# A change to a kernel

A Trainium2 kernel in raw Bass. Each change is traced through the code before it is run; then its result is given, and at the end why.

## The inputs

From the reference program:

~~~python
D_MODEL = 1024
BATCH = 1
SEQ = 128
DEPTH = 2
DEC_BATCH = 1
DEC_SEQ = 256
PAST_LEN = 128
GRID_W = 64
N_EVEN = (DEPTH + 1) // 2
N_ODD = DEPTH // 2
H_RET = 4
RET_DK = 128
RET_DV = 128
RET_W = H_RET * RET_DV
RET_CHUNK = 128
H_DIFF = 4
DIFF_QK = 64
DIFF_V = 128
DIFF_W = H_DIFF * DIFF_V
Q_BLOCK = 128
ROPE_BASE = 10000.0
HY_BANDS = 16
HY_EMB = 1 + 2 * HY_BANDS
HY_FH = 64
HY_DECAY_TARGET = 1e-2
HY_FAST = 0.3
HY_SLOW = 1.5
HY_SHIFT = 0.05
N_EXPERTS = 16
N_GROUPS = 4
TOP_K = 2
D_FF_EXPERT = 512
ALPHA = (2 * DEPTH) ** 0.25
BETA = (8 * DEPTH) ** -0.25
LN_EPS = 1e-5
kernel_name = 'hybrid_retention_diffattn_hyena_moe_diffusion_step'
~~~

The reference program's inputs, by name, type and shape:

~~~text
x_prompt: float32 [1, 128, 1024]
x_sample: float32 [1, 256, 1024]
cache_diff_k: float32 [1, 1, 128, 4, 128]
cache_diff_v: float32 [1, 1, 128, 4, 128]
state_ret_fwd: float32 [1, 1, 4, 128, 128]
state_ret_bwd: float32 [1, 1, 4, 128, 128]
c: float32 [1, 1024]
c_ctx: float32 [1024]
ada_w: float32 [2, 1024, 6144]
ada_b: float32 [2, 6144]
ln_w: float32 [2, 2, 1024]
ln_b: float32 [2, 2, 1024]
ev_w_in: float32 [1, 1024, 3584]
ev_w_out: float32 [1, 1024, 1024]
ret_decay_fwd: float32 [1, 4]
ret_decay_bwd: float32 [1, 4]
ret_gn_w: float32 [1, 512]
diff_lambda: float32 [1, 4, 64]
diff_subln_w: float32 [1, 128]
hy_w_in: float32 [1, 1024, 3072]
hy_conv_w: float32 [1, 3, 3072]
hy_conv_b: float32 [1, 3072]
hy_ffn_w1: float32 [1, 33, 64]
hy_ffn_b1: float32 [1, 64]
hy_ffn_w2: float32 [1, 64, 64]
hy_ffn_b2: float32 [1, 64]
hy_ffn_w3: float32 [1, 64, 2048]
hy_freq: float32 [1, 64]
hy_filter_bias: float32 [1, 1024]
hy_w_out: float32 [1, 1024, 1024]
router_w: float32 [1024, 16]
router_bias: float32 [16]
moe_w_gate: float32 [2, 16, 1024, 512]
moe_w_up: float32 [2, 16, 1024, 512]
moe_w_down: float32 [2, 16, 512, 1024]
~~~

## The kernel

This version passes the check below. Parts that the changes do not touch are left out, as marked.

~~~python
import math
from contextlib import ExitStack
import concourse.bass as bass
from concourse import mybir
import numpy as np
F32 = mybir.dt.float32
I32 = mybir.dt.int32
ACT = mybir.ActivationFunctionType
ALU = mybir.AluOpType
AX = mybir.AxisListType.X
P = 128
D = 1024
KT = D // P
NT = 3
T = NT * P
CTX = P
H = 4
EV_CHUNKS = 7
NE = 16
NG = 4
FT = 4
BLK = 32
HALF = 256
MAX_BLOCKS = NE + 2 * T // BLK
HY_T = 24
FH = 64
EMB = 33
ALPHA = 4 ** 0.25
EPS = 1e-5
LAM_INIT = 0.8 - 0.6 * math.exp(0.0)
QK_SCALE = 64 ** -0.5
BIG = 1e30
ROUND = 1.5 * 2.0 ** 23
TWO_PI_HI = 6.28125
TWO_PI_LO = 2 * math.pi - 6.28125
RING = 6
MOE_RING = 9
CHUNK = 4096
STAGING = RING - 1
ADA_ORDER = [(0, 0), (0, 1), (0, 3), (0, 2), (0, 4), (0, 5), (1, 0), (1, 1), (1, 2), (1, 3), (1, 4), (1, 5)]
COLUMN_PAIRS = [p for p in ADA_ORDER if p[1] not in (2, 5)]
GATE_PAIRS = [p for p in ADA_ORDER if p[1] in (2, 5)]
def pair_chunks(layer, q):
    return [("ada", layer, 2 * q), ("ada", layer, 2 * q + 1)]
def matrix_chunks(name, first, last):
    return [(name, 0, c) for c in range(first, last)]
BEFORE = (pair_chunks(0, 0) + pair_chunks(0, 1) + matrix_chunks("ev_in", 0, 3) + pair_chunks(0, 3) + matrix_chunks("ev_in", 3, 7)
          + pair_chunks(0, 2) + pair_chunks(0, 4) + pair_chunks(0, 5) + matrix_chunks("ev_out", 0, 2))
BETWEEN = (pair_chunks(1, 0) + pair_chunks(1, 1) + pair_chunks(1, 2) + pair_chunks(1, 3) + matrix_chunks("hy_in", 0, 6)
# ... lines 50 to 53 left out
CHUNKS = MOE1 + 3 * NE
def ring_slots():
    slots = [(i + 4) % STAGING for i in range(len(BEFORE))] + [i % MOE_RING for i in range(3 * NE)]
    slots += [(i + 3) % STAGING for i in range(len(BETWEEN) - 5)] + [0, 1, 2, 3, 4] + [i % MOE_RING for i in range(3 * NE)]
    seen = [0] * MOE_RING
    held, full, before = [None] * MOE_RING, [], []
    for n, slot in enumerate(slots):
        seen[slot] += 1
        full.append(16 * seen[slot])
        before.append(held[slot])
        held[slot] = n
    return slots, full, before
SLOT, FULL, PREVIOUS = ring_slots()
K_ID, K_TRI, K_ONE, K_KEYG, K_KEYE, K_WF, K_LEFT, K_J, K_SIDE = 0, 128, 256, 384, 388, 404, 407, 408, 409
K_N = 473
M_RELF, M_RELB, M_MF, M_MB, M_XI, M_XB, M_RC, M_RS, M_DC, M_DS = (
    0, 128, 256, 384, 512, 640, 768, 1024, 1280, 1408)
M_N = 1536
DFT_N = 1280
def constants():
    i = np.arange(P)
    keep = np.zeros((P, K_N))
    keep[:, K_ID:K_ID + P] = np.eye(P)
    keep[:, K_TRI:K_TRI + P] = i[:, None] < i[None, :]
    keep[:, K_ONE:K_ONE + P] = 1
    keep[:, K_KEYG:K_KEYG + NG] = NG - np.arange(NG)
    keep[:, K_KEYE:K_KEYE + NE] = NE - np.arange(NE)
    n_ctx, n_smp = 2 * CTX - 1, 2 * (T - CTX) - 1
    keep[:, K_WF] = np.where(i == 0, 1, 2) / n_ctx
    keep[:, K_WF + 1] = np.where(i == 0, 1, 2) / n_smp
    keep[:, K_WF + 2] = 2 / n_smp
    keep[:, K_LEFT] = P - 1 - i
    keep[:, K_J] = i
    for side in range(2):
        for s in range(BLK):
            keep[[2 * side * BLK + s, (2 * side + 1) * BLK + s], K_SIDE + side * BLK + s] = 1
    mix = np.zeros((P, M_N))
    rel = i[None, :] - i[:, None]
    scale = P ** -0.5
    mix[:, M_RELF:M_RELF + P] = np.maximum(rel, 0)
    mix[:, M_RELB:M_RELB + P] = np.maximum(-rel, 0)
    mix[:, M_MF:M_MF + P] = (rel >= 0) * scale
    mix[:, M_MB:M_MB + P] = (rel <= 0) * scale
    mix[:, M_XI:M_XI + P] = i[None, :] + 1
    mix[:, M_XB:M_XB + P] = P - i[None, :]
    for tile in range(2):
        t = np.arange(tile * P, tile * P + P)
        for width, c0, s0 in ((128, M_RC, M_RS), (64, M_DC, M_DS)):
            quarter = width // 4
            inv = (10000.0 ** (-np.arange(quarter, dtype=np.float32) / quarter)).astype(np.float32)
            for a, pos in enumerate((t // 64, t % 64)):
                ang = (pos[:, None].astype(np.float32) * inv[None, :]).astype(np.float64)
                for two in range(2):
                    at = tile * width + (2 * a + two) * quarter
                    mix[:, c0 + at:c0 + at + quarter] = np.cos(ang)
                    mix[:, s0 + at:s0 + at + quarter] = np.sin(ang) * (1 if two else -1)
    dft = np.zeros((P, DFT_N))
    for n, base, tiles in ((n_ctx, 0, 1), (n_smp, 256, 2)):
# ... lines 112 to 129 left out
def trunk_program(nc, a, out):
    ctx = ExitStack()
    with ctx:
        def sb(name, shape, dt=F32):
            return ctx.enter_context(nc.sbuf_tensor(name, shape, dt))
        def sem(name):
            return ctx.enter_context(nc.semaphore(name))
        ring = sb("ring", [P, RING, CHUNK])
# ... lines 138 to 140 left out
        keep = sb("keep", [P, K_N])
# ... lines 142 to 145 left out
        bank = [ctx.enter_context(nc.psum_tensor(f"bank{i}", [P, 512], F32))[:, :] for i in range(8)]
        slots = nc.dram_tensor("slot_rows", [(MAX_BLOCKS + 2) * BLK, D], F32).ap()
        gates = nc.dram_tensor("gate_rows", [2, 2, 2, D], F32).ap()
        def at(off, *dims, rows=P, src=arena):
            n = math.prod(dims)
            v = src[0:rows, off:off + n]
            if len(dims) == 2:
                return v.rearrange("p (a b) -> p a b", b=dims[1])
            if len(dims) == 3:
                return v.rearrange("p (a b c) -> p a b c", b=dims[1], c=dims[2])
            return v
        top = [0]
        def tiny(*dims, rows=P):
            off = top[0]
            top[0] += math.prod(dims)
            return at(off, *dims, rows=rows, src=small)
        ident = keep[:, K_ID:K_ID + P]
        tri = keep[:, K_TRI:K_TRI + P]
        ones = keep[:, K_ONE:K_ONE + P]
        sides = keep[:, K_SIDE:K_SIDE + 2 * BLK]
        xf = x[:, :, :].rearrange("p t d -> p (t d)")
        hf = hT[:, :, :].rearrange("p k t -> p (k t)")
        router_w = tiny(KT, NE)
        router_b = tiny(NE)
        condT = tiny(KT * 2 + 32)
        modT = tiny(48, 2)
        gn_w = tiny(512)
        lam_in = tiny(4, 64)
        subln = tiny(P)
# ... lines 175 to 191 left out
        QR, KR, VR, GR, QD, KD, VD = range(EV_CHUNKS)
# ... lines 193 to 202 left out
        s_out = at(18432, 2, H, P)
        zeros = at(18432, D, rows=BLK)
        decay_bwd = s1[:, 0]
        qrT = at(0, H, T, src=hf)
        krT = at(1536, H, T, src=hf)
        rope_tmp = at(0, 512, src=xf)
        qxi = at(0, 4, H, P, src=xf)
        kz23 = at(2048, 2, 512, src=xf)
        ck_raw = at(2560, 512, src=xf)
        probs = at(0, 2, 2, 384, src=xf)
        adiff = at(1536, 2, 384, src=xf)
        adT = at(2304, 2, 384, src=xf)
        h_tok = at(0, NT, D)
        slot_in = at(3072, HALF)
        slot_inT = at(3328, 2, 4, BLK)
        gu_rows = at(3584, 512)
        silu_g = at(4096, FT, BLK)
        act_T = at(4224, FT, BLK)
        slot_out = at(4352, HALF)
        SPARE = 7168
        picked = at(8192, NT, 2, D)
        x0T = at(0, KT, T)
        ufT = at(3072, KT, T)
        u_tok = at(6144, NT, 512)
        win = [at(7680, NT, 512), at(0, NT, 512, src=hf)]
        hsd = at(9216, 2, NT, 512)
        spec = at(12288, 2, NT, 512)
        prod = at(15360, 4, 512)
        w3 = [at(12288, 2, 512, rows=FH), at(1536, 2, 512, rows=FH, src=hf)]
        vT = at(15360, 2, T)
        dft = at(17408, DFT_N)
        feat = at(18688, T, rows=EMB)
        arg = at(16384, T, rows=FH)
        turns = at(16768, T, rows=FH)
        sinT = at(19072, T, rows=FH)
        w1 = at(9216, FH, rows=EMB)
        w2 = at(9344, FH, rows=FH)
        xf_rows = hf.rearrange("p (t d) -> p t d", t=NT)
        LN_AT = [(0, at(4096, NT, D)), (14336, None), (3072, xf_rows), (14336, None)]
        R0 = 4608
        def rt(k, *dims):
            return at(R0 + 48 * k, *dims)
# ... lines 245 to 281 left out
        cT_mm, cT_act, cT_dve = sem("cT_mm"), sem("cT_act"), sem("cT_dve")
        mix_mm = [sem("mix_mm0"), sem("mix_mm1")]
        ln_in, ln_var, ln_sd, ln_rstd, ln_nrm, ln_w, x_rdy = [sem(n) for n in (
            "ln_in", "ln_var", "ln_sd", "ln_rstd", "ln_nrm", "ln_w", "x_ready")]
        x_again = sem("x_again")
        rlog_mm, rscore, htok_mm, htok_act = [sem(n) for n in ("rlog_mm", "rscore", "htok_mm", "htok_act")]
        mask_rdy, pos_mm, table_rdy, idx_rdy, zero_rdy, zeroed, scattered, ln_first = [sem(n) for n in (
            "mask_ready", "pos_mm", "table_ready", "idx_ready", "zero_ready", "zeroed", "scattered", "rows_scaled")]
        MS = [{n: sem(f"{n}_{layer}") for n in (
            "row_in", "rowT_mm", "rowT", "gu_mm", "gu_out", "guT_mm", "silu", "act", "down_mm", "slot_evac",
            "slot_stored")} for layer in range(2)]
        fmm, farg, fsin = sem("filter_mm"), sem("filter_arg"), sem("filter_sin")
        hyc_mm, hyc = sem("hycols_mm"), sem("hycols")
        hy_mm, hy_act, hy_dve = sem("hy_mm"), sem("hy_act"), sem("hy_dve")
        taps_in = [sem("taps_in0"), sem("taps_in1")]
        dft_in = sem("dft_in")
        tap_mm, tap_dve, sp_mm, sp_act, ut_mm, ut_act, us_mm, us_dve, inv_mm, inv_dve = [sem(n) for n in (
            "tap_mm", "tap_dve", "spec_mm", "spec_act", "ut_mm", "ut_act", "us_mm", "us_dve", "inv_mm", "inv_dve")]
        lnrow_in = sem("lnrow_in")
# ... lines 301 to 306 left out
        OUT_DMAS = 4
        def cols(w, c):
            return w[:, c * 512:(c + 1) * 512].rearrange("(k p) n -> p k n", p=P)
        def chunk_of(n):
            return BEFORE[n] if n < MOE0 else BETWEEN[n - HYBRID1]
        def chunk_at(*what):
            return BEFORE.index(what) if what in BEFORE else HYBRID1 + BETWEEN.index(what)
        def chunk_src(n):
            name, layer, c = chunk_of(n)
            return cols(a[{"ada": "ada_w", "ev_in": "ev_w_in", "ev_out": "ev_w_out", "hy_in": "hy_w_in", "hy_out": "hy_w_out"}[name]][layer], c)
        def used(n):
            name, layer, c = chunk_of(n)
            if name == "ada":
                return ada_mm, ADA_ORDER.index((layer, c // 2)) + 1
            if name == "ev_in":
                return proj_mm, NT * (c + 1)
            if name == "hy_in":
                return hy_mm, 4 * (c + 1)
            return mix_mm[0 if name == "ev_out" else 1], NT * (c + 1)
        def full(n):
            return ring_full[SLOT[n]], FULL[n]
        def slot_of(n):
            s = SLOT[n]
            return ring[:, s, :] if s < RING else at(SPARE + (s - RING) * CHUNK, CHUNK)
        def slot8(n):
            return slot_of(n).rearrange("p (k n) -> p k n", k=KT)
        def slot4(n):
            return slot_of(n).rearrange("p (k n) -> p k n", k=FT)
        def expert_matrix(sp, layer, e, s, j):
            src = a[("moe_w_gate", "moe_w_up", "moe_w_down")[j]][layer].rearrange("e d f -> (e d) f")
            rows = D if j < 2 else 512
            src = src[bass.ds(e * rows, rows), :].rearrange("(p k) n -> p k n" if j < 2 else "(k p) n -> p k n", p=P)
            dst = slot8(s + j) if j < 2 else slot4(s + j)
            sp.dma_start(dst, src).then_inc(ring_full[SLOT[s + j]], 16)
        block = ctx.enter_context(nc.Block())
        def counter(eng, name, value):
            reg = eng.alloc_register(name)
            eng.reg_mov(reg, value)
            return reg
        def wait_counted(eng, semaphore, reg, step):
            eng.wait_ge(semaphore, reg)
            eng.reg_add(reg, reg, step)
        def ln_rows(pool, n):
            off = LN_AT[n][0]
            l, s = n // 2, n % 2
            g = at(off, 2, D)
            pool.wait_ge(gate_out[n], 64)
            for group in range(2):
                pool.dma_start(g[:, group, :], gates[l, s, group:group + 1, :].to_broadcast([P, D])).then_inc(lnrow_in, 16)
            pool.dma_start(at(off + 2 * D, D), a["ln_w"][l, s:s + 1, :].to_broadcast([P, D])).then_inc(lnrow_in, 16)
            pool.dma_start(at(off + 3 * D, D), a["ln_b"][l, s:s + 1, :].to_broadcast([P, D])).then_inc(lnrow_in, 16)
        def ln_sum(n, t):
            r = LN_AT[n][1]
            return picked[:, t, 0, :] if r is None else r[:, t, :]
        def pool_ln(pool, n):
            b = at(LN_AT[n][0] + 3 * D, D)
            pool.wait_ge(ln_w, n + 1)
            pool.tensor_tensor(x[:, 0, :], ln_sum(n, 0), b, ALU.add).then_inc(x_rdy, 1)
        def pool_gates(pool, n):
            l, q = GATE_PAIRS[n]
            pool.wait_ge(mod_row, ADA_ORDER.index((l, q)) + 1)
            for j in range(4):
                pool.dma_start(gates[l, n % 2, :, j * HALF:j * HALF + HALF],
                               mod_rows[q][j * 32:j * 32 + 2, :]).then_inc(gate_out[n], 16)
        def pool_moe(pool, l):
            S = MS[l]
# ... lines 373 to 383 left out
            def row_quarters(block):
                pool.dma_start(slot_in, slots[bass.ds(block * BLK, BLK), :].rearrange("s (q c) -> (s q) c", q=4)).then_inc(S["row_in"], 16)
            row_quarters(0)
            with pool.Fori(1, blocks + 1) as b:
                pool.wait_ge(S["rowT_mm"], b)
                row_quarters(b)
            before_last = pool.value_load(table[0:1, NE - 1:NE], min_val=NE - 1, max_val=MAX_BLOCKS)
            pool.wait_ge(S["down_mm"], before_last)
            pool.tensor_tensor(idle, wsel[:, 0, 0:1], wsel[:, 0, 0:1], ALU.add).then_inc(idle_set, 1)
            pool.wait_ge(idle_set, 2 * l + 1)
            ln_rows(pool, 2 * l + 1)
            pool.wait_ge(S["row_in"], blocks * 16 + 16)
            pool.wait_ge(S["slot_stored"], blocks * 64 + 64)
            pool.wait_ge(S["rowT"], blocks + 1)
            pool.tensor_tensor(idle, wsel[:, 0, 0:1], wsel[:, 0, 0:1], ALU.add).then_inc(idle_set, 1)
            pool.wait_ge(idle_set, 2 * l + 2)
            for t in range(NT):
                for r in range(2):
                    pool.indirect_dma_start(picked[:, t, r, :], None, slots[:, :],
                                            bass.IndirectOffsetOnAxis(ap=idx[:, r * NT + t:r * NT + t + 1], axis=0)).then_inc(gathered[t], 16)
        def hy_half_loads(pool, half):
            for k in range(2):
                pool.dma_start(w3[half][:, k, :], a["hy_ffn_w3"][0][:, k * D + half * 512:k * D + half * 512 + 512]).then_inc(taps_in[half], 16)
            pool.dma_start(win[half], a["c_win"][:, half * 512:half * 512 + 512].rearrange("(t p) n -> p t n", p=P)).then_inc(taps_in[half], 16)
        ROPED = (QR, KR, QD, KD)
        def act_proj_count(c):
            return sum(1 if k in ROPED else NT for k in range(c + 1))
        def dve_proj_count(c):
            return sum(2 if k in ROPED else 0 for k in range(c + 1))
        def act_ada(act, l, q, b):
            act.wait_ge(ada_mm, ADA_ORDER.index((l, q)) + 1)
            act.activation(mod_rows[q], b[:, 0:HALF], ACT.Copy).then_inc(mod_row, 1)
        def pe_condition(pe):
            pe.wait_ge(cond_act, 1)
            pe.transpose(bank[7][:, 0:16], cond_rows, ident[0:16, 0:16]).then_inc(condT_mm, 1)
            pe.wait_ge(condT_rdy, 1)
# ... lines 420 to 432 left out
        def pe_ada_columns(pe, l, q, b):
            pe.wait_ge(mod_row, ADA_ORDER.index((l, q)) + 1)
            for j in range(2):
                last = pe.transpose(b[:, j * P:(j + 1) * P], mod_rows[q][:, j * P:(j + 1) * P], ident)
            last.then_inc(modT_mm, 1)
        def dve_ada_columns(dve, l, q, b):
            dve.wait_ge(modT_mm, COLUMN_PAIRS.index((l, q)) + 1)
            src = b[:, 0:2 * P].rearrange("p (j o s) -> p o j s", j=2, o=4)[:, :, :, 0:2]
            dst = modT[:, 8 * q:8 * q + 8, :].rearrange("p (o j) g -> p o j g", o=4)
            if q in (0, 3):
                dve.tensor_copy(dst, src).then_inc(modT_rdy, 1)
            else:
                dve.tensor_scalar(dst, src, 1.0, None, ALU.add).then_inc(modT_rdy, 1)
        def pe_modulate(pe, m):
            for k in range(KT):
                if k >= 4:
                    pe.wait_ge(hT_dve if k % 2 else hT_act, 4 * m + (k - 4) // 2 + 1)
                for t in range(NT):
                    if k == 0 and m > 0:
                        pe.wait_ge(x_rdy, NT * (m - 1) + t + 1)
                    last = pe.transpose(bank[3 + k % 4][:, t * P:(t + 1) * P], x[:, t, k * P:(k + 1) * P], ident)
                last.then_inc(xT_mm, 1)
# ... lines 455 to 472 left out
        QKT = [(QR, qrT), (KR, krT), (QD, qdT), (KD, kdT)]
# ... lines 474 to 529 left out
            def to_keys(u):
                t = u // H
                pe.wait_ge(dcomb, u + 1)
                if u >= 1:
                    pe.wait_ge(daT, u)
                for j in range(1 if t == 0 else 3):
                    last = pe.transpose(bank[4][:, j * P:(j + 1) * P], adiff[:, u % 2, j * P:(j + 1) * P], ident)
                last.then_inc(daT_mm, 1)
            def values(u):
                t, h = divmod(u, H)
                pe.wait_ge(daT, u + 1)
                vs = [proj[:, 0, VD]] if t == 0 else [proj[:, 1, VD], proj[:, 2, VD], cv.rearrange("p h e -> p (h e)")]
                for j, v in enumerate(vs):
                    last = pe.matmul(bank[5 + t][:, h * P:(h + 1) * P], adT[:, u % 2, j * P:(j + 1) * P], v[:, h * P:(h + 1) * P],
                                     start=j == 0, stop=j == len(vs) - 1)
                last.then_inc(dpv_mm, 1)
# ... lines 546 to 572 left out
        def pe_output(pe, n0, src, done):
            for half in range(2):
                pe.wait_ge(*full(n0 + half))
                for t in range(NT):
                    for k in range(KT):
                        last = pe.matmul(bank[2 * t + half], src[:, k, t * P:(t + 1) * P], slot8(n0 + half)[:, k, :],
                                         start=k == 0, stop=k == KT - 1)
                    last.then_inc(done, 1)
        def pe_moe(pe, l, first):
            S = MS[l]
# ... lines 583 to 601 left out
                last = pe.matmul(bank[6][:, NT * NE:(NT + 1) * NE], ones, mask[:, s, :], start=s == 0, stop=s == NT - 1)
            last.then_inc(pos_mm, 1)
            pe.wait_ge(htok_act, 6 * (l + 1))
            pe.wait_ge(table_rdy, l + 1)
            def rows_to_channels():
                wait_counted(pe, S["row_in"], rows_due, 16)
                for j in range(2):
                    last = pe.transpose(bank[0][:, j * P:(j + 1) * P], slot_in[:, j * P:(j + 1) * P], ident)
                last.then_inc(S["rowT_mm"], 1)
            def gate_and_up(s, half, pair):
                for side, w in enumerate((slot8(s), slot8(s + 1))):
                    for odd in range(2):
                        tile = 2 * side + odd
                        last = pe.matmul(bank[1 + half][tile * BLK:(tile + 1) * BLK, 0:HALF], slot_inT[:, odd, pair, :],
                                         w[:, 2 * pair + odd, half * HALF:(half + 1) * HALF], start=pair == 0, stop=pair == 3)
                return last
            def features(b, half):
                pe.wait_ge(S["gu_out"], b * 2 + (half + 1))
                for f in range(2):
                    at_f = half * HALF + f * P
                    last = pe.matmul(bank[3 + half][:, f * 2 * BLK:(f + 1) * 2 * BLK], gu_rows[:, at_f:at_f + P], sides, start=True, stop=True)
                last.then_inc(S["guT_mm"], 1)
            def down(s, f):
                for q in range(4):
                    last = pe.matmul(bank[5][q * BLK:(q + 1) * BLK, 0:HALF], act_T[:, f, :],
                                     slot4(s + 2)[:, f, q * HALF:(q + 1) * HALF], start=f == 0, stop=f == FT - 1)
                return last
            def block_of_expert(b, s, down_due):
                pe.wait_ge(S["rowT"], b + 1)
                for pair in range(4):
                    last = gate_and_up(s, 0, pair)
                last.then_inc(S["gu_mm"], 1)
                gate_and_up(s, 1, 0)
                gate_and_up(s, 1, 1)
                features(b, 0)
                gate_and_up(s, 1, 2)
                gate_and_up(s, 1, 3).then_inc(S["gu_mm"], 1)
                rows_to_channels()
                features(b, 1)
                pe.wait_ge(S["act"], b * 2 + 1)
                pe.wait_ge(S["slot_evac"], b + 1)
                pe.wait_ge(full(s + 2)[0], down_due)
                down(s, 0)
                down(s, 1)
                pe.wait_ge(S["act"], b * 2 + 2)
                down(s, 2)
                down(s, 3).then_inc(S["down_mm"], 1)
            rows_due = counter(pe, f"rows_due{l}", 16)
            weights_due = [counter(pe, f"weights_due{l}{j}", full(first + j)[1]) for j in range(MOE_RING)]
            def expert(e, begin, end):
                for j in range(2):
                    wait_counted(pe, full(first + 3 * e + j)[0], weights_due[3 * e + j], 16)
                with pe.Fori(begin, end) as b:
                    block_of_expert(b, first + 3 * e, weights_due[3 * e + 2])
                pe.reg_add(weights_due[3 * e + 2], weights_due[3 * e + 2], 16)
            def last_expert(n, begin, end):
                for j in range(2):
                    pe.wait_ge(*full(n + j))
                with pe.Fori(begin, end) as b:
                    block_of_expert(b, n, full(n + 2)[1])
# ... lines 662 to 668 left out
            blocks = pe.value_load(table[0:1, NE:NE + 1], min_val=NE, max_val=MAX_BLOCKS)
            pe.wait_ge(S["rowT"], blocks + 1)
            pe.wait_ge(S["slot_evac"], blocks + 1)
        def pe_hyena(pe):
            pe.wait_ge(hT_act, 4 * 3)
            pe.wait_ge(hT_dve, 4 * 3)
            for c in range(HY_T):
# ... lines 676 to 679 left out
                if c == 2:
                    pe.wait_ge(dft_in, 16 * 4)
                    pe.matmul(bank[7][0:FH, 0:T], w1, feat, start=True, stop=True).then_inc(fmm, 1)
                if c == 5:
                    pe.wait_ge(fsin, 1)
                    pe.matmul(bank[7][0:FH, 0:T], w2, sinT, start=True, stop=True).then_inc(fmm, 1)
                for k in range(KT):
                    last = pe.matmul(bank[c % 3][:, 0:T], slot8(n)[:, k, (c % 4) * P:(c % 4 + 1) * P], hT[:, k, :],
# ... lines 688 to 691 left out
            def taps(u):
                pe.wait_ge(taps_in[u // NT], 16 * 3)
                for semaphore, value in tap_banks_read[u]:
                    pe.wait_ge(semaphore, value)
                for r in range(2):
                    last = pe.matmul(bank[tap_bank(u) + r], sinT[:, u % NT * P:(u % NT + 1) * P], w3[u // NT][:, r, :],
                                     start=True, stop=True)
                last.then_inc(tap_mm, 1)
            tap_banks_read = [[], [], [(tap_dve, 1)], [(us_dve, 2)], [(us_dve, 3), (inv_dve, 4)], [(tap_dve, 4)]]
            def input_to_tokens(half):
                if half:
                    pe.wait_ge(ut_act, NT)
                for t in range(NT):
                    for j in range(4):
                        last = pe.transpose(bank[4 + t][:, j * P:(j + 1) * P], ufT[:, 4 * half + j, t * P:(t + 1) * P], ident)
                    last.then_inc(ut_mm, 1)
# ... lines 708 to 757 left out
        def tap_bank(u):
            return 2 * (u % 2)
        def us_bank(m):
            return 2 * (m % 2)
        def inv_bank(u):
            return 0 if u % 2 else 7
        last_dft = [None]
        def pe_dft(pe, o, src, m, comp):
            if m == 0:
                last_dft[0] = pe.matmul(o, dft[:, comp * P:(comp + 1) * P], src[:, 0, :], start=True, stop=True)
                return
            for t in range(2):
                off = 256 + (comp * 2 + t) * 256 + (m - 1) * P
                last_dft[0] = pe.matmul(o, dft[:, off:off + P], src[:, 1 + t, :], start=t == 0, stop=t == 1)
        KZ = [(proj[:, 1, KD, :], 0), (proj[:, 2, KD, :], 0), (kz23[:, 0, :], 1), (kz23[:, 1, :], 2)]
        MIX_DMAS = 3
        ZERO_STEP = 6
        ZERO_DMAS = (MAX_BLOCKS + 2) // ZERO_STEP
        CONST_ALL = 16 * 6
        def chain(eng, s, count):
            def link(ins):
                count[0] += 1
                ins.then_inc(s, 1)
                eng.wait_ge(s, count[0])
            return link
        def filter_sine(act, i):
            act.wait_ge(farg, i + 1)
            act.activation(sinT, arg, ACT.Sin).then_inc(fsin, 1)
        def hy_dst(c):
            return x0T[:, c, :] if c < 8 else ufT[:, c - 8, :] if c < 16 else vT[:, c % 2, :]
        def mod_cols(m):
            sh = 24 * (m % 2)
            return (lambda k, g: modT[:, sh + 8 + k, g:g + 1]), (lambda k, g: modT[:, sh + k, g:g + 1])
        def act_modulate(act, m):
            scale, shift = mod_cols(m)
            act.wait_ge(modT_rdy, 2 * (m + 1))
            for k in range(0, KT, 2):
                act.wait_ge(xT_mm, KT * m + k + 1)
                for g, ts in enumerate((slice(0, P), slice(P, T))):
                    last = act.activation(hT[:, k, ts], bank[3 + k % 4][:, ts], ACT.Identity, bias=shift(k, g), scale=scale(k, g))
                last.then_inc(hT_act, 1)
        def dve_modulate(dve, m):
            scale, shift = mod_cols(m)
            dve.wait_ge(modT_rdy, 2 * (m + 1))
            for k in range(1, KT, 2):
                dve.wait_ge(xT_mm, KT * m + k + 1)
                for g, ts in enumerate((slice(0, P), slice(P, T))):
                    last = dve.tensor_scalar(hT[:, k, ts], bank[3 + k % 4][:, ts], scale(k, g), shift(k, g), ALU.mult, ALU.add)
                last.then_inc(hT_dve, 1)
# ... lines 807 to 828 left out
            def gated_half(t, half):
                hs = slice(half * 512, half * 512 + 512)
                return dve.tensor_tensor(ln_sum(n, t)[:, hs], bank[2 * t + half], g[:, 0 if t == 0 else 1, hs], ALU.mult)
# ... lines 832 to 859 left out
            def centre(t):
                dve.wait_ge(ln_var, NT * n + t + 1)
                link(dve.scalar_tensor_tensor(ln_sum(n, t), ln_sum(n, t), mv[:, t, 0:1], w, ALU.subtract, ALU.mult))
            def rescale(t):
                dve.wait_ge(ln_sd, NT * n + t + 1)
                link(dve.reciprocal(rstd[:, t:t + 1], sd[:, t:t + 1]))
                dve.wait_ge(x_rdy, NT * n + t)
                dve.scalar_tensor_tensor(x[:, t, :], ln_sum(n, t), rstd[:, t:t + 1], b, ALU.mult, ALU.add).then_inc(x_rdy, 1)
# ... lines 868 to 874 left out
        def act_moe(act, l):
            S = MS[l]
            act.wait_ge(rlog_mm, l + 1)
            act.activation(score.rearrange("p t e -> p (t e)"), bank[7][:, 0:NT * NE], ACT.Sigmoid).then_inc(rscore, 1)
            for u in range(6):
                act.wait_ge(htok_mm, 6 * l + u + 1)
                act.activation(h_tok[:, u // 2, :].rearrange("p (k j s) -> p j s k", k=KT, j=KT)[:, u % 2 * 4:u % 2 * 4 + 4],
                               bank[u].rearrange("p (j s k) -> p j s k", j=4, k=KT), ACT.Copy).then_inc(htok_act, 1)
            act.wait_ge(table_rdy, l + 1)
            act.sem_inc(S["slot_stored"], 64)
            blocks = act.value_load(table[0:1, NE:NE + 1], min_val=NE, max_val=MAX_BLOCKS)
            with act.Fori(0, blocks) as b:
                for half in range(2):
                    act.wait_ge(S["guT_mm"], b * 2 + (half + 1))
                    act.activation(silu_g[:, 2 * half:2 * half + 2, :],
                                   bank[3 + half][:, 0:4 * BLK].rearrange("p (f s) -> p f s", f=2)[:, :, 0:BLK],
                                   ACT.Silu).then_inc(S["silu"], 1)
                act.wait_ge(S["slot_evac"], b + 2)
                for q in range(4):
                    act.dma_start(slots[bass.ds(b * BLK, BLK), q * HALF:(q + 1) * HALF], slot_out[q * BLK:(q + 1) * BLK, :]).then_inc(S["slot_stored"], 16)
            act.wait_ge(S["down_mm"], blocks)
        def dve_moe(dve, link, l):
            S = MS[l]
            dve.wait_ge(rscore, l + 1)
            dve.wait_ge(router_in, 32)
            link(dve.tensor_tensor(sel, score, router_b.rearrange("p (o e) -> p o e", o=1).to_broadcast([P, NT, NE]), ALU.add))
# ... lines 901 to 908 left out
            def first_max(o, src, key, n):
                link(dve.tensor_reduce(rmx, src, AX, ALU.max))
                mb = rmx.rearrange("p (t o) -> p t o", o=1).to_broadcast([P, NT, n])
                link(dve.tensor_tensor(o, src, mb, ALU.is_equal))
                link(dve.tensor_tensor(o, o, key.rearrange("p (o e) -> p o e", o=1).to_broadcast([P, NT, n]), ALU.mult))
                link(dve.tensor_reduce(rmx, o, AX, ALU.max))
                link(dve.tensor_tensor(o, o, mb, ALU.is_equal))
# ... lines 916 to 936 left out
            for m in range(2, T // BLK):
                link(dve.scalar_tensor_tensor(nblk[:, 0, :], tot, float(m * BLK), nblk[:, 0, :], ALU.is_gt, ALU.add))
            cur, nxt = 0, 1
            for step in (1, 2, 4, 8):
# ... lines 941 to 947 left out
            pos = bank[6][:, 0:NT * NE].rearrange("p (t e) -> p t e", e=NE)
            link(dve.scalar_tensor_tensor(soff, b3, float(BLK), pos, ALU.mult, ALU.add))
            for r, oh in enumerate((oh0, oh1)):
                link(dve.tensor_tensor(eq, oh, soff, ALU.mult))
                link(dve.tensor_reduce(slot_f[:, r, :], eq, AX, ALU.add))
                dve.tensor_copy(idx[:, r * NT:(r + 1) * NT], slot_f[:, r, :]).then_inc(idx_rdy, 1)
            dve.wait_ge(table_rdy, l + 1)
            blocks = dve.value_load(table[0:1, NE:NE + 1], min_val=NE, max_val=MAX_BLOCKS)
            def rows_in():
                return dve.tensor_copy(slot_inT, bank[0][:, 0:HALF].rearrange("p (j s q) -> p j q s", j=2, q=4)).then_inc(S["rowT"], 1)
            def rows_out(b, half):
                dve.wait_ge(S["gu_mm"], b * 2 + (half + 1))
                dve.tensor_copy(gu_rows[:, half * HALF:(half + 1) * HALF], bank[1 + half][:, 0:HALF]).then_inc(S["gu_out"], 1)
            def gated(b, half):
                up = bank[3 + half][:, 0:4 * BLK].rearrange("p (f s) -> p f s", f=2)[:, :, BLK:2 * BLK]
                dve.wait_ge(S["silu"], b * 2 + (half + 1))
                dve.tensor_tensor(act_T[:, 2 * half:2 * half + 2, :], silu_g[:, 2 * half:2 * half + 2, :], up, ALU.mult).then_inc(S["act"], 1)
            dve.sem_inc(S["slot_evac"], 1)
            dve.wait_ge(S["rowT_mm"], 1)
            rows_in()
            with dve.Fori(0, blocks) as b:
                rows_out(b, 0)
                gated(b, 0)
                rows_out(b, 1)
                dve.wait_ge(S["rowT_mm"], b + 2)
                rows_in()
                gated(b, 1)
                dve.wait_ge(S["down_mm"], b + 1)
                dve.wait_ge(S["slot_stored"], b * 64 + 64)
                dve.tensor_copy(slot_out, bank[5][:, 0:HALF]).then_inc(S["slot_evac"], 1)
        @block.sync
        def _(sp):
            for dst, src in ((cond_rows[0:8, :], a["c_ctx"].rearrange("(k p) -> k p", p=P)),
                             (cond_rows[8:16, :], a["c"][0].rearrange("(k p) -> k p", p=P)), (keep[:, :], a["c_keep"])):
                sp.dma_start(dst, src).then_inc(first_in, 16)
            sp.wait_ge(bias_zero, 1)
            sp.dma_start(ada_bias[0:24, :], a["ada_b"].rearrange("l (c n) -> (l c) n", n=512)).then_inc(first_in, 16)
            def load(n):
                before = PREVIOUS[n]
                if before is not None and MOE0 <= before < HYBRID1:
                    expert_through(0, (before - MOE0) // 3, (before - MOE0) % 3)
                elif before is not None:
                    sp.wait_ge(*used(before))
                sp.dma_start(slot8(n), chunk_src(n)).then_inc(ring_full[SLOT[n]], 16)
            def expert_through(layer, e, j):
                ends = sp.value_load(table[0:1, bass.ds(e + 1, 1)], min_val=1, max_val=MAX_BLOCKS)
                if j < 2:
                    sp.wait_ge(MS[layer]["gu_mm"], ends * 2)
                else:
                    sp.wait_ge(MS[layer]["down_mm"], ends)
            def load_moe(layer, first):
                for e in (0, 2, 1):
                    if e == 2 and layer == 0:
                        sp.wait_ge(cT_mm, KT)
                        sp.wait_ge(out_done, 16 * OUT_DMAS)
                    if e == 2 and layer == 1:
                        sp.wait_ge(inv_dve, KT)
                    for j in range(3):
                        n = first + 3 * e + j
                        if SLOT[n] == STAGING:
                            sp.wait_ge(modT_mm, 4 * (layer + 1))
                            sp.wait_ge(gate_out[2 * layer], 64)
                            sp.wait_ge(gate_out[2 * layer + 1], 64)
                        elif SLOT[n] < STAGING:
                            sp.wait_ge(*used(PREVIOUS[n]))
                        expert_matrix(sp, layer, e, first + 3 * e, j)
                sp.wait_ge(table_rdy, layer + 1)
                def next_expert(e, group):
                    for j in range(3):
                        if j != 1:
                            expert_through(layer, e - 3, j)
                        expert_matrix(sp, layer, e, first + 3 * group, j)
                with sp.Fori(1, NE // 3) as three:
                    for group in range(3):
                        next_expert(three * 3 + group, group)
                next_expert(NE - 1, 0)
# ... lines 1024 to 1029 left out
            for t in range(NT):
                sp.wait_ge(x_rdy, 3 * NT + t + 1)
                sp.dma_start(out[0][0] if t == 0 else out[1][0, (t - 1) * P:t * P, :], x[:, t, :]).then_inc(x_out, 16)
            sp.wait_ge(x_out, 16 * NT)
            sp.wait_ge(out_done, 16 * OUT_DMAS)
        @block.gpsimd
        def gpsimd_program(pool):
# ... lines 1037 to 1046 left out
            for b in range(0, MAX_BLOCKS + 2, ZERO_STEP):
                pool.dma_start(rows[:, b:b + ZERO_STEP, :],
                               zeros.rearrange("p (o n) -> p o n", o=1).to_broadcast([BLK, ZERO_STEP, D])).then_inc(zeroed, 16)
            pool.wait_ge(xT_mm, KT)
            pool.dma_start(ck_raw, a["cache_diff_k"][0, 0].rearrange("t h d -> t (h d)")).then_inc(ck_in, 16)
# ... lines 1052 to 1116 left out
        def scalar_program(act):
# ... lines 1118 to 1125 left out
            act.wait_ge(first_in, 16 * 4)
            act.activation(cond_rows, cond_rows, ACT.Silu).then_inc(cond_act, 1)
            act.dma_start(x[:, 0, :], a["x_prompt"][0]).then_inc(x_in, 16)
            act.dma_start(x[:, 1:3, :], a["x_sample"][0].rearrange("(t p) d -> p t d", p=P)).then_inc(x_in, 16)
# ... lines 1130 to 1154 left out
            for c in range(EV_CHUNKS):
                for t in range(1 if c in ROPED else NT):
                    act.wait_ge(proj_mm, NT * c + t + 1)
                    act.activation(proj[:, t, c, :], bank[3 * (c % 2) + t], ACT.Silu if c == GR else ACT.Copy).then_inc(proj_act, 1)
                if c == 2:
                    act_ada(act, 0, 3, bank[6])
# ... lines 1161 to 1173 left out
            def exps(u):
                t = u // H
                n = P if t == 0 else 3 * P
                act.wait_ge(dmax, u + 1)
                if u >= 2:
                    act.wait_ge(dcomb, u - 1)
                for r in range(2):
                    last = act.activation(probs[:, u % 2, r, 0:n], bank[2 * (u % 2) + r][:, 0:n], ACT.Exp,
                                          bias=nmx[:, u, r:r + 1], scale=QK_SCALE, accum_out=ssum[:, u, r:r + 1])
                last.then_inc(dexp, 1)
# ... lines 1184 to 1220 left out
            for half in range(2):
# ... lines 1222 to 1225 left out
                for m in range(NT):
                    for comp in range(2):
                        act.wait_ge(sp_mm, 2 * (NT * half + m) + comp + 1)
                        act.activation(spec[:, comp, m, :], bank[2 + comp], ACT.Copy, scale=keep[:, K_WF + m:K_WF + m + 1]).then_inc(sp_act, 1)
            act_ln(act, 2)
            act_modulate(act, 3)
# ... lines 1232 to 1331 left out
            def row_max(u):
                n = P if u < H else 3 * P
                dve.wait_ge(dsc_mm, u + 1)
                for r in range(2):
                    last = dve.tensor_reduce(mx[:, u, r:r + 1], bank[2 * (u % 2) + r][:, 0:n], AX, ALU.max)
                link(last)
                dve.tensor_scalar(nmx[:, u, :], mx[:, u, :], -QK_SCALE, None, ALU.mult).then_inc(dmax, 1)
            def combine(u):
                n = P if u < H else 3 * P
                dve.wait_ge(dexp, u + 1)
                link(dve.reciprocal(rsum[:, u, :], ssum[:, u, :]))
                link(dve.tensor_scalar(rsum[:, u, 1:2], rsum[:, u, 1:2], lam[:, 0:1], None, ALU.mult))
                if u >= 2:
                    dve.wait_ge(daT_mm, u - 1)
                link(dve.tensor_scalar(adiff[:, u % 2, 0:n], probs[:, u % 2, 1, 0:n], rsum[:, u, 1:2], None, ALU.mult))
                dve.scalar_tensor_tensor(adiff[:, u % 2, 0:n], probs[:, u % 2, 0, 0:n], rsum[:, u, 0:1], adiff[:, u % 2, 0:n],
                                         ALU.mult, ALU.add).then_inc(dcomb, 1)
# ... lines 1349 to 1384 left out
            def filter_argument(i):
                dve.wait_ge(fmm, i + 1)
                if i:
                    dve.wait_ge(fsin, 1)
                link(dve.tensor_scalar(arg, bank[7][0:FH, 0:T], ffn_cols[:, 1 + i:2 + i], ffn_cols[:, 0:1], ALU.add, ALU.mult))
                link(dve.tensor_scalar(turns, arg, 1 / (2 * math.pi), ROUND, ALU.mult, ALU.add))
                link(dve.tensor_scalar(turns, turns, ROUND, None, ALU.subtract))
                link(dve.scalar_tensor_tensor(arg, turns, -TWO_PI_HI, arg, ALU.mult, ALU.add))
                link(dve.scalar_tensor_tensor(arg, turns, -TWO_PI_LO, arg, ALU.mult, ALU.add))
                dve.tensor_scalar(arg, arg, 3.1415925, -3.1415925, ALU.min, ALU.max).then_inc(farg, 1)
# ... lines 1395 to 1456 left out
_INS = ['x_prompt', 'x_sample', 'cache_diff_k', 'cache_diff_v', 'state_ret_fwd', 'state_ret_bwd', 'c', 'c_ctx',
# ... lines 1458 to 1461 left out
_OUTS = [(1, 128, 1024), (1, 256, 1024), (1, 1, 128, 4, 128), (1, 1, 128, 4, 128), (1, 1, 4, 128, 128), (1, 1, 4, 128, 128)]
def kernel(**inputs):
# ... lines 1464 to 1467 left out
    for name, value in [(n, inputs[n]) for n in _INS] + list(constants().items()):
        v = np.ascontiguousarray(value)
        arrays[f"in_{name}_dram"] = v
        args[name] = nc.dram_tensor(f"in_{name}_dram", v.shape, mybir.dt.from_np(v.dtype), kind="ExternalInput").ap()
    outs = [nc.dram_tensor(f"out_{i}_dram", shape, F32, kind="ExternalOutput").ap() for i, shape in enumerate(_OUTS)]
# ... lines 1473 to 1476 left out
~~~

## The check

Each version is built for the chip and then run in the instruction-level simulator with its race detector on. The run must end, and the outputs must be finite and agree with the reference within bounds. A version can fail by a data race, a semaphore race, a deadlock, NaN or inf, wrong values, a read of memory that it has not written, or a refusal by the build. The simulator fills memory that was never written with NaN and refuses most reads of bytes that still belong to an earlier tile. The race detector takes semaphore waits and drains, with what follows from them, as order. Queue order serves between TensorE's matmuls and transposes, except in the row-tile case below; on another engine it does not order a compute instruction's write after an earlier compute instruction's read, whatever the distance. It also counts as data races, when nothing orders them, two engines on one PSUM bank and 32-partition quadrant, reads included; two matmuls from different row tiles of one tiling mode into one bank and quadrant; and two Pool instructions in which different Q7 cores both read or both write the same 16 partitions, the cores being counted from each operand's start partition. A wait on an engine's compute instruction covers its earlier compute instructions. Most reads of SBUF or PSUM bytes last written under another tensor's name are refused, padding included.

## Change 1, to the kernel above

~~~diff
--- before.py
+++ after.py
@@ -64,8 +64,8 @@
         held[slot] = n
     return slots, full, before
 SLOT, FULL, PREVIOUS = ring_slots()
-K_ID, K_TRI, K_ONE, K_KEYG, K_KEYE, K_WF, K_LEFT, K_J, K_SIDE = 0, 128, 256, 384, 388, 404, 407, 408, 409
-K_N = 473
+K_ID, K_TRI, K_ONE, K_KEYG, K_KEYE, K_WF, K_LEFT, K_J = 0, 128, 256, 384, 388, 404, 407, 408
+K_N = 409
 M_RELF, M_RELB, M_MF, M_MB, M_XI, M_XB, M_RC, M_RS, M_DC, M_DS = (
     0, 128, 256, 384, 512, 640, 768, 1024, 1280, 1408)
 M_N = 1536
@@ -84,9 +84,6 @@
     keep[:, K_WF + 2] = 2 / n_smp
     keep[:, K_LEFT] = P - 1 - i
     keep[:, K_J] = i
-    for side in range(2):
-        for s in range(BLK):
-            keep[[2 * side * BLK + s, (2 * side + 1) * BLK + s], K_SIDE + side * BLK + s] = 1
     mix = np.zeros((P, M_N))
     rel = i[None, :] - i[:, None]
     scale = P ** -0.5
@@ -162,7 +159,6 @@
         ident = keep[:, K_ID:K_ID + P]
         tri = keep[:, K_TRI:K_TRI + P]
         ones = keep[:, K_ONE:K_ONE + P]
-        sides = keep[:, K_SIDE:K_SIDE + 2 * BLK]
         xf = x[:, :, :].rearrange("p t d -> p (t d)")
         hf = hT[:, :, :].rearrange("p k t -> p (k t)")
         router_w = tiny(KT, NE)
@@ -215,8 +211,8 @@
         h_tok = at(0, NT, D)
         slot_in = at(3072, HALF)
         slot_inT = at(3328, 2, 4, BLK)
-        gu_rows = at(3584, 512)
-        silu_g = at(4096, FT, BLK)
+        silu_g = at(3584, FT, BLK)
+        act_rows = at(3712, FT, BLK)
         act_T = at(4224, FT, BLK)
         slot_out = at(4352, HALF)
         SPARE = 7168
@@ -288,7 +284,7 @@
         mask_rdy, pos_mm, table_rdy, idx_rdy, zero_rdy, zeroed, scattered, ln_first = [sem(n) for n in (
             "mask_ready", "pos_mm", "table_ready", "idx_ready", "zero_ready", "zeroed", "scattered", "rows_scaled")]
         MS = [{n: sem(f"{n}_{layer}") for n in (
-            "row_in", "rowT_mm", "rowT", "gu_mm", "gu_out", "guT_mm", "silu", "act", "down_mm", "slot_evac",
+            "row_in", "rowT_mm", "rowT", "gu_mm", "silu", "gated", "act", "down_mm", "slot_evac",
             "slot_stored")} for layer in range(2)]
         fmm, farg, fsin = sem("filter_mm"), sem("filter_arg"), sem("filter_sin")
         hyc_mm, hyc = sem("hycols_mm"), sem("hycols")
@@ -332,10 +328,14 @@
             return slot_of(n).rearrange("p (k n) -> p k n", k=KT)
         def slot4(n):
             return slot_of(n).rearrange("p (k n) -> p k n", k=FT)
+        def pair_of(n):
+            s = SLOT[n]
+            two = ring[:, s:s + 2, :].rearrange("p w c -> p (w c)") if s < RING else at(SPARE + (s - RING) * CHUNK, 2 * CHUNK)
+            return two.rearrange("p (w k n) -> p w k n", w=2, k=KT)
         def expert_matrix(sp, layer, e, s, j):
             src = a[("moe_w_gate", "moe_w_up", "moe_w_down")[j]][layer].rearrange("e d f -> (e d) f")
             rows = D if j < 2 else 512
-            src = src[bass.ds(e * rows, rows), :].rearrange("(p k) n -> p k n" if j < 2 else "(k p) n -> p k n", p=P)
+            src = src[bass.ds(e * rows, rows), :].rearrange("(p k) n -> p k n", p=P)
             dst = slot8(s + j) if j < 2 else slot4(s + j)
             sp.dma_start(dst, src).then_inc(ring_full[SLOT[s + j]], 16)
         block = ctx.enter_context(nc.Block())
@@ -608,19 +608,12 @@
                 for j in range(2):
                     last = pe.transpose(bank[0][:, j * P:(j + 1) * P], slot_in[:, j * P:(j + 1) * P], ident)
                 last.then_inc(S["rowT_mm"], 1)
-            def gate_and_up(s, half, pair):
-                for side, w in enumerate((slot8(s), slot8(s + 1))):
-                    for odd in range(2):
-                        tile = 2 * side + odd
-                        last = pe.matmul(bank[1 + half][tile * BLK:(tile + 1) * BLK, 0:HALF], slot_inT[:, odd, pair, :],
-                                         w[:, 2 * pair + odd, half * HALF:(half + 1) * HALF], start=pair == 0, stop=pair == 3)
+            def gate_and_up(s, k):
+                both = pair_of(s)
+                for q in range(4):
+                    last = pe.matmul(bank[1][q * BLK:(q + 1) * BLK, 0:HALF], slot_inT[:, k % 2, k // 2, :],
+                                     both[:, :, k, q * P:(q + 1) * P], start=k == 0, stop=k == KT - 1)
                 return last
-            def features(b, half):
-                pe.wait_ge(S["gu_out"], b * 2 + (half + 1))
-                for f in range(2):
-                    at_f = half * HALF + f * P
-                    last = pe.matmul(bank[3 + half][:, f * 2 * BLK:(f + 1) * 2 * BLK], gu_rows[:, at_f:at_f + P], sides, start=True, stop=True)
-                last.then_inc(S["guT_mm"], 1)
             def down(s, f):
                 for q in range(4):
                     last = pe.matmul(bank[5][q * BLK:(q + 1) * BLK, 0:HALF], act_T[:, f, :],
@@ -628,16 +621,10 @@
                 return last
             def block_of_expert(b, s, down_due):
                 pe.wait_ge(S["rowT"], b + 1)
-                for pair in range(4):
-                    last = gate_and_up(s, 0, pair)
+                for k in range(KT):
+                    last = gate_and_up(s, k)
                 last.then_inc(S["gu_mm"], 1)
-                gate_and_up(s, 1, 0)
-                gate_and_up(s, 1, 1)
-                features(b, 0)
-                gate_and_up(s, 1, 2)
-                gate_and_up(s, 1, 3).then_inc(S["gu_mm"], 1)
                 rows_to_channels()
-                features(b, 1)
                 pe.wait_ge(S["act"], b * 2 + 1)
                 pe.wait_ge(S["slot_evac"], b + 1)
                 pe.wait_ge(full(s + 2)[0], down_due)
@@ -884,10 +871,10 @@
             act.sem_inc(S["slot_stored"], 64)
             blocks = act.value_load(table[0:1, NE:NE + 1], min_val=NE, max_val=MAX_BLOCKS)
             with act.Fori(0, blocks) as b:
+                act.wait_ge(S["gu_mm"], b + 1)
                 for half in range(2):
-                    act.wait_ge(S["guT_mm"], b * 2 + (half + 1))
                     act.activation(silu_g[:, 2 * half:2 * half + 2, :],
-                                   bank[3 + half][:, 0:4 * BLK].rearrange("p (f s) -> p f s", f=2)[:, :, 0:BLK],
+                                   bank[1][:, 0:P].rearrange("p (r f) -> p f r", f=FT)[:, 2 * half:2 * half + 2, :],
                                    ACT.Silu).then_inc(S["silu"], 1)
                 act.wait_ge(S["slot_evac"], b + 2)
                 for q in range(4):
@@ -955,23 +942,22 @@
             blocks = dve.value_load(table[0:1, NE:NE + 1], min_val=NE, max_val=MAX_BLOCKS)
             def rows_in():
                 return dve.tensor_copy(slot_inT, bank[0][:, 0:HALF].rearrange("p (j s q) -> p j q s", j=2, q=4)).then_inc(S["rowT"], 1)
-            def rows_out(b, half):
-                dve.wait_ge(S["gu_mm"], b * 2 + (half + 1))
-                dve.tensor_copy(gu_rows[:, half * HALF:(half + 1) * HALF], bank[1 + half][:, 0:HALF]).then_inc(S["gu_out"], 1)
             def gated(b, half):
-                up = bank[3 + half][:, 0:4 * BLK].rearrange("p (f s) -> p f s", f=2)[:, :, BLK:2 * BLK]
+                up = bank[1][:, P:2 * P].rearrange("p (r f) -> p f r", f=FT)[:, 2 * half:2 * half + 2, :]
+                two = slice(2 * half, 2 * half + 2)
                 dve.wait_ge(S["silu"], b * 2 + (half + 1))
-                dve.tensor_tensor(act_T[:, 2 * half:2 * half + 2, :], silu_g[:, 2 * half:2 * half + 2, :], up, ALU.mult).then_inc(S["act"], 1)
+                dve.tensor_tensor(act_rows[:, two, :], silu_g[:, two, :], up, ALU.mult).then_inc(S["gated"], 1)
+                dve.wait_ge(S["gated"], b * 2 + (half + 1))
+                dve.transpose(act_T[:, two, :].rearrange("p f s -> p (f s)"),
+                              act_rows[:, two, :].rearrange("p f s -> p (f s)")).then_inc(S["act"], 1)
             dve.sem_inc(S["slot_evac"], 1)
             dve.wait_ge(S["rowT_mm"], 1)
             rows_in()
             with dve.Fori(0, blocks) as b:
-                rows_out(b, 0)
                 gated(b, 0)
-                rows_out(b, 1)
+                gated(b, 1)
                 dve.wait_ge(S["rowT_mm"], b + 2)
                 rows_in()
-                gated(b, 1)
                 dve.wait_ge(S["down_mm"], b + 1)
                 dve.wait_ge(S["slot_stored"], b * 64 + 64)
                 dve.tensor_copy(slot_out, bank[5][:, 0:HALF]).then_inc(S["slot_evac"], 1)
@@ -992,7 +978,7 @@
             def expert_through(layer, e, j):
                 ends = sp.value_load(table[0:1, bass.ds(e + 1, 1)], min_val=1, max_val=MAX_BLOCKS)
                 if j < 2:
-                    sp.wait_ge(MS[layer]["gu_mm"], ends * 2)
+                    sp.wait_ge(MS[layer]["gu_mm"], ends)
                 else:
                     sp.wait_ge(MS[layer]["down_mm"], ends)
             def load_moe(layer, first):
~~~

### Trace

1. The hunks in order.
- Constants: `K_SIDE` and the `sides` columns go, and `K_N` falls from 473 to 409.
- Arena: `gu_rows` goes, `silu_g` moves to 3584..3711, and `act_rows` is new at 3712..3839. `act_T` stays at 4224 and `slot_out` at 4352.
- Semaphores: `gu_out` and `guT_mm` go, and `gated` comes.
- `pair_of` is a new view of two adjacent ring slots. `expert_matrix` now loads the down matrix as `(p k) n`.
- PE: `gate_and_up(s, k)` writes bank 1 only, `features` goes, and `gu_mm` rises once per block.
- ACT: waits `gu_mm >= b+1` and reads `bank[1][:, 0:P]` twice.
- DVE: `rows_out` goes. `gated` reads `bank[1][:, P:2P]`, writes `act_rows`, then transposes into `act_T`.
- SP: `expert_through` waits `gu_mm >= ends`.

2. Constants. `K_SIDE` was the last field. `K_J` is column 408, so a width of 409 holds it. The printed users of `sides` are all removed. Line 142 on and other left-out lines cannot be checked for the name.

3. `pair_of`. MoE slots are `i % 9`, so the first slot of an expert is 0, 3 or 6. Slots 0,1 and 3,4 lie in `ring`. For slot 6 the view starts at 7168 and runs 8192 columns to 15360, which is exactly slots 6 and 7. Expert 15 has i = 45, slot 0. In `both[:, :, k, q*P:(q+1)*P]` the operand is 128 partitions by 2 by 128, with steps 4096 and 1, giving 256 columns against an output of 256. That is within one bank (1024 of 2048 bytes), and partitions come from dim 0.

4. Does the arithmetic still agree? The weights are `(p k) n` with k = 8, so channel 8p+k meets `slot_inT[:, k % 2, k // 2, :]`, the same pairing as the old `2 * pair + odd`. Bank 1 row 32q+s, column 128w+n holds feature 128q+n of slot s. The silu view puts column n = 4r+f at `silu_g[32q+s, f, r]`, and the up view is alike. A 32×32 block transpose gives `act_T[32q+r, f, s]`, feature 128q+4r+f = 4p+f with p = 32q+r. The down matrix, `(p k) n` over 512 rows with k = 4, holds row 4p+f at `[:, f, :]`. These agree. The Trainium skill's VectorE page describes the DVE transpose as independently transposed 32×32 blocks, which is what this needs.

5. Accumulation flags. For k = 0 each q starts in its own quadrant of bank 1; k = 1..7 add. Clearing is per bank and quadrant, as the Trainium skill's PSUM page has it, so q = 1 does not clear q = 0. All four use 128 rows, hence one row tile. This closes.

6. Semaphores over trips. Block 0: PE waits `rowT >= 1`, `gu_mm` becomes 1, and ACT waits `gu_mm >= 1`. `silu` becomes 1 and 2, `gated` 1 and 2, `act` 1 and 2. PE then runs `rows_to_channels()` and waits `act >= 1`, `slot_evac >= 1` and, before `down(s, 2)`, `act >= 2`. Block 5: ACT waits `gu_mm >= 6`, and DVE waits `silu >= 11` and `>= 12`. The last block has b = blocks-1 and DVE waits `rowT_mm >= blocks+1`; the pool loop loads that extra row block. `expert_through` with `ends` matches one increment per block. DVE now runs `gated(b, 1)` before its `rowT_mm` wait, and that needs only `silu`, so no cycle appears.

7. Are the SBUF buffers reused safely? `act_rows` half 0 is written, `gated >= 2b+1` is awaited, and the transpose reads it. The next trip's write comes after DVE's `down_mm >= b+1`, which PE reaches only after `act >= 2b+2`. `act_T` is overwritten after that same `down_mm`. `silu_g` is rewritten by ACT after `gu_mm >= b+2`, which PE issues after `act >= 2b+2`. `slot_inT` is rewritten after `rowT_mm >= b+2`, behind all gate matmuls. No overlap exists between 3584..3712, 3712..3840 and 4224..4352.

8. Is bank 1 overwritten early by block b+1? PE passed `act >= 2b+2`, which follows both DVE reads and, through `silu`, both ACT reads. Closed against PE.

9. Do ACT and DVE meet on bank 1? ACT's loop, for half 0 and then half 1, issues `act.activation(silu_g[:, 2 * half:...], bank[1][:, 0:P]...)` with `.then_inc(S["silu"], 1)`. Between the two halves ACT has no wait; the only one, `gu_mm >= b+1`, stands before the loop. DVE in `gated(b, 0)` does `dve.wait_ge(S["silu"], b * 2 + 1)` and then reads `bank[1][:, P:2 * P]` over all 128 partitions. At b = 0, `silu` reaches 1 when half 0 ends. DVE's tensor_tensor is then free to start, while ACT's second activation reads bank 1 on the same four quadrants.

10. Could anything order that pair? DVE's half-0 read precedes `gated` = 1 and `act` = 1, but ACT waits on neither; its next wait is `slot_evac >= b+2`, after the second activation. DVE waits for `silu >= 2b+2` only in `gated(b, 1)`, after the half-0 read. So neither direction is ordered. In the earlier version half 0 read bank 3 and half 1 read bank 4, so the same overlap touched different banks. Disjoint columns do not help: the Trainium skill's PSUM page states that ScalarE and VectorE reads of one bank and quadrant collide, even at different columns, and the check counts reads too.

11. Remaining places. `gated(b, 1)` reads after both activations: ordered. Bank 1 holds `h_tok` transposes earlier, covered by `htok_act >= 6 * (l + 1)`. Banks 3 and 4 fall idle. The transpose is SBUF to SBUF with 64 columns, two 32-wide blocks. The builder's acceptance of a fp32 transpose and of a three-dimensional moving operand cannot be settled from the printed lines.

12. Weighing. The layout, counters and reuse of SBUF all close. The unordered ACT half-1 read and DVE half-0 read of bank 1 arise in every block of both layers, whatever the routing. A build refusal over the new operands is a small remaining possibility. The forecast is a data race, as a PSUM bank conflict in the first MoE block.

Verdict before the run: it fails with a data race (chance of passing: 4 in 100).

### Result

The version failed with a data race.

~~~text
PsumBankConflict: PSUM bank conflict (core 0): DVE READ(bank1) and the earlier Activation READ(bank1) both use PSUM bank 1, partitions 0-31, and nothing orders them: the earlier instruction is Activation instruction #141 and engine DVE is only synchronized with Activation instructions through #140.
Prior Instruction I-3680 : ACT Activation out=[dt.float32@arena_set+3648:[[19456, 128], [1, 64]]] in=[dt.float32@bank1_set+2:[[512, 128], [1, 2], [4, 32]], 0, 1, 0] func=ActivationFunctionType.Silu  update:S[silu_0]++1
Current Instruction I-4609 : DVE TensorTensor wait:S[silu_0]>=R[DVE_tmp_4606] out=[dt.float32@arena_set+3712:[[19456, 128], [1, 64]]] in=[dt.float32@arena_set+3584:[[19456, 128], [1, 64]], dt.float32@bank1_set+128:[[512, 128], [1, 2], [4, 32]]] op=AluOpType.mult  update:S[gated_0]++1
~~~

## Trying a fix

Steps 9 and 10 found this fault: I-3680 is the half-1 `Silu` read, Activation #141, and I-4609 is DVE's half-0 `up` read of bank 1; its `silu` wait covers only #140. DVE's first read must wait for both activations of the block.

~~~diff
--- before.py
+++ after.py
@@ -946,5 +946,5 @@
                 up = bank[1][:, P:2 * P].rearrange("p (r f) -> p f r", f=FT)[:, 2 * half:2 * half + 2, :]
                 two = slice(2 * half, 2 * half + 2)
-                dve.wait_ge(S["silu"], b * 2 + (half + 1))
+                dve.wait_ge(S["silu"], b * 2 + 2)
                 dve.tensor_tensor(act_rows[:, two, :], silu_g[:, two, :], up, ALU.mult).then_inc(S["gated"], 1)
                 dve.wait_ge(S["gated"], b * 2 + (half + 1))
~~~

Both DVE reads of bank 1 now follow both ACT reads. ACT reaches its second activation without waiting on DVE, so no cycle arises. The next block's ACT reads follow `gu_mm`, which PE raises after `act >= 2b+2`, so the reverse direction is ordered too. No count or space changes. The remaining risk is a fault that the stop in the first block hid, such as wrong values from the new transpose or a left-out `gu_mm` wait; a pass is likely. Chance of passing: 87 in 100.

The patched version passed the check.

The check reports no further fault in the patched program; it was not run on a chip. The patch cures the fault: every DVE read of bank 1 in a block now follows both ACT reads. It gives up the overlap of DVE's half-0 multiply with ACT's half-1 `Silu`. In `gated(b, 1)` the wait is already met, and harmless. The printed lines show no other place to mend.

## Why change 1 failed

The rule is in the check and on the PSUM page named in step 10: two engines on one bank and 32-partition quadrant at the same time collide, reads at disjoint columns included. Before the change, half 0 used bank 3 and half 1 bank 4, so a per-half `silu` count was enough. A chip would be harmed when the reads overlap: that page measures ScalarE against VectorE reads as `PSUM_COLLISION` with mostly wrong data.

The trace in hindsight. The forecast was right, and steps 9 and 10 decided it. Step 11 left open whether the builder takes the fp32 DVE transpose and the operand from `pair_of`; the patched version keeps both, so both are accepted, and the layout argument of step 4 agrees with the reference in the simulator. Step 2 rested in part on left-out lines for the name `sides`; the pass gives no sign of a leftover use.

To carry over. When work that was split over two PSUM banks is folded into one bank, check each pair of engines that use the same 32-partition quadrant of it, reads and writes alike: a semaphore raised after the first half does not keep a second engine's access apart from the first engine's second half, even at disjoint columns.
